# A change to a kernel

A Trainium2 kernel in Tile. Each change is traced through the code before it is run; then its result is given, and at the end why.

## The inputs

From the reference program:

~~~python
D_MODEL = 1024
BATCH = 1
SEQ = 512
DEPTH = 2
A_PATTERNS = ((128, 1), (512, 4), (2048, 16))
A_GROUPS = 3
A_HEADS = 8
A_HEAD_DIM = 64
A_WIDTH = A_HEADS * A_HEAD_DIM
A_BLOCK = 128
M_HEADS = 16
M_Q_LORA = 256
M_KV_LORA = 128
M_NOPE = 64
M_ROPE = 32
M_V = 64
M_WIDTH = M_HEADS * M_V
ROPE_THETA = 10000.0
Q_BLOCK = 128
REL_BUCKETS = 32
REL_MAX_DIST = 2048
N_BIAS_HEADS = A_GROUPS * A_HEADS
EPS = 1e-6
NEG_INF = -1e30
SPLIT_SIZES = (3 * A_GROUPS * A_WIDTH, A_WIDTH, M_Q_LORA, M_KV_LORA, M_ROPE, M_WIDTH, 2 * D_MODEL)
D_IN = sum(SPLIT_SIZES)
SPLIT_IDX = tuple(sum(SPLIT_SIZES[:i + 1]) for i in range(len(SPLIT_SIZES) - 1))
CONV_WIDTH = D_MODEL
CONV_K = 3
POOL_WIDTH = D_MODEL
POOL_GROUPS = 4
POOL_WINDOWS = (2, 4, 8, 16)
N_HEADS = 16
N_KV_HEADS = 4
HEAD_DIM = D_MODEL // N_HEADS
WINDOW = 128
BLOCK = 128
N_BUCKETS = 32
MAX_DISTANCE = 128
N_BRANCHES = 3
D_FF = -(-8 * D_MODEL // (3 * 256)) * 256
NEG_INF_2 = -1e30
Q_WIDTH = N_HEADS * HEAD_DIM
def setup_inputs(seed=0):
    out = dict(first_inputs(seed))
    for name, value in second_inputs(seed + 1).items():
        if name != "x":
            out[name + "_2"] = value
    return out
def setup_inputs(seed=0):
    import zlib
    import numpy as np
    out = dict(_drawn_inputs(seed))
    spreads = {}
    factors = {'b_ada': 8.0,
     'norm_g': 8.0,
     'q_norm_g': 8.0,
     'kv_norm_g': 8.0,
     'final_norm_g': 12.909,
     'pool_scale_2': 15.353,
     'attn_sink_2': 64.0,
     'g_ffn_2': 3.027,
     'g_final_2': 8.057,
     'g_mix_2': 2.85,
     'rel_bias_2': 6.016}
    for name, (base, spread) in spreads.items():
        noise = np.random.default_rng([zlib.crc32(name.encode()), seed]).standard_normal(out[name].shape)
        drawn = base * np.exp(spread * noise) if base else spread * noise
        out[name] = __import__('jax').numpy.asarray(drawn.astype(out[name].dtype))
    for name, factor in factors.items():
        out[name] = (out[name] * factor).astype(out[name].dtype)
    return out
~~~

## The kernel

This version passes the check below. Parts that the changes do not touch are left out, as marked.

~~~python
import numpy as np
import concourse.bacc as bacc
import concourse.bass as bass
import concourse.tile as tile
from concourse import mybir
from concourse.bass_utils import run_bass_kernel_spmd
from concourse.masks import make_identity
F32 = mybir.dt.float32
F32R = mybir.dt.float32r
BF16 = mybir.dt.bfloat16
I32 = mybir.dt.int32
AF = mybir.ActivationFunctionType
ALU = mybir.AluOpType
AX = mybir.AxisListType
P = 128
S = 512
D = 1024
KD = D // P
DEPTH = 2
# ... lines 20 to 29 left out
MM = 3500
MS = 300
BF = 5000
BT = 7000
BM = 7000
# ... lines 35 to 41 stand in the diff
DG = 2000
MG = 2000
FIRST = 24
EPS = 1e-6
AG, AH, AD = 3, 8, 64
AW = AH * AD
MH = 16
MLA_SCALE = 96 ** -0.5
O_Z = 3 * AG * AW
O_CQ = O_Z + AW
# ... lines 52 to 56 left out
B_K, B_V, B_GA, B_GP, B_GT = 5120, 5376, 5632, 6656, 7680
# ... lines 58 to 65 left out
def shape_constants():
    hot1 = np.zeros((33, NT1), np.float32)
# ... lines 68 to 75 left out
    hot2 = np.zeros((33, NT2), np.float32)
# ... lines 77 to 80 left out
    mask = np.zeros((P, 4 * P), np.float32)
    mask[:, 3 * P:] = np.where(np.arange(P)[None, :] <= np.arange(P)[:, None], 0.0, NEG)
    edge = np.ones((4, 16), np.float32)
    for g, w in enumerate(POOL_W):
        for t in range(w // 2):
            edge[g, t] = w / (t + w // 2)
        for t in range(S - w // 2 + 1, S):
            edge[g, 16 - (S - t)] = w / (S - t + w // 2)
    edge = np.broadcast_to(edge.reshape(1, 64), (P, 64))
    inv = (1.0 / np.power(np.float32(10000.0), np.arange(0, 32, 2, dtype=np.float32) / np.float32(32))).astype(np.float32)
    row = np.arange(P)
    freq = np.tile(inv, 8).reshape(P, 1)
    sign = np.where(row % 64 < 32, 1.0, -1.0).reshape(P, 1)
    parity = np.stack([row % 32 < 16, row % 32 >= 16], axis=1)
    small = np.ascontiguousarray(np.concatenate([mask, edge, freq, sign, parity], axis=1), np.float32)
# ... lines 96 to 102 stand in the diff
        self.end = None
def lay_out(get, cols, k0, k1):
    def lay(inputs):
        w = get(inputs)
        w = w[k0 * P:k1 * P][:, cols]
        return w.reshape(k1 - k0, P, -1).transpose(1, 0, 2).reshape(P, -1)
    return lay
class Order:
    def __init__(self):
        self.items, self.now = [], 0.0
    def put(self, it):
        for dep, lag in it.after:
            assert dep.end is not None
            self.now = max(self.now, dep.end + lag)
        self.now += it.cost
        it.end = self.now
        self.items.append(it)
    def add(self, items):
        for it in items:
            self.put(it)
    def weave(self, *streams, hold=0):
        total = [sum(i.cost for i in x) or 1 for x in streams]
        at, done = [0] * len(streams), [0.0] * (len(streams) - 1) + [float(hold)]
        while True:
            best = None
            for k, x in enumerate(streams):
                if at[k] == len(x):
                    continue
                it = x[at[k]]
                if any(dep.end is None for dep, _ in it.after):
                    continue
                wait = max([0.0] + [dep.end + lag - self.now for dep, lag in it.after])
                key = (wait, (done[k] + it.cost / 2) / total[k])
                if best is None or key < best[0]:
                    best = (key, k)
            if best is None:
                assert all(at[k] == len(x) for k, x in enumerate(streams))
                return
            k = best[1]
            it = streams[k][at[k]]
# ... lines 143 to 149 left out
class Kernel:
    RAW, HL, AHEAD = 4, 4, 3
# ... lines 152 to 158 left out
        self.hp = pool("hilo", self.HL)
# ... lines 160 to 168 left out
    def t(self, dt=F32, shape=(P, S)):
        return self.tp.tile(list(shape), dt, tag="t", name=self.name("t"))
    def ps(self):
        return self.psp.tile([P, S], F32, tag="ps", name=self.name("ps"))
    def small(self, n):
        return self.sp.tile([P, n], F32, tag=f"s{n}", name=self.name("sm"))
    def held(self, n, dt=F32, tag=None):
        return self.cp.tile([P, n], dt, tag=tag or f"held{n}", name=self.name("held"))
# ... lines 177 to 179 left out
    def split(self, y, shift=None, factor=None):
        nc = self.nc
        hi, lo = self.t(F32R), self.t(F32R)
        if factor is not None:
            nc.scalar.activation(hi, y, AF.Copy, scale=factor)
            nc.vector.scalar_tensor_tensor(lo, y, factor, hi.bitcast(F32), ALU.mult, ALU.subtract)
        elif shift is None:
            nc.scalar.copy(hi, y)
            nc.vector.tensor_tensor(lo, y, hi.bitcast(F32), ALU.subtract)
        else:
            nc.scalar.activation(hi, y, AF.Identity, bias=shift)
            nc.vector.scalar_tensor_tensor(lo, y, shift, hi.bitcast(F32), ALU.add, ALU.subtract)
        return hi, lo
    def splits(self, ys):
# ... lines 194 to 196 left out
        for hi, y in zip(his, ys):
            nc.scalar.copy(hi, y)
        for hi, lo, y in zip(his, los, ys):
            nc.vector.tensor_tensor(lo, y, hi.bitcast(F32), ALU.subtract)
# ... lines 201 to 206 left out
    def proj(self, get, cols, K, x, evac, m=P, step=8, grain=2, part=slice(0, S)):
        kt, out, box = K // P, [], {}
        for a in range(0, kt, step):
            b = min(kt, a + step)
            for c in range(a, b, grain):
                def fn(tiles, a=a, c=c, d=min(b, c + grain)):
                    if c == 0:
                        box["ps"] = self.ps()
                    if c == a:
                        box["w"], = tiles
                    ps, xs = box["ps"], x()
                    hi, lo = box["w"]
                    for k in range(c, d):
                        s = slice((k - a) * m, (k - a + 1) * m)
                        self.mm3(ps[:m, part], (hi[:, s], lo[:, s]), [v[:, part] for v in xs[k]], k == 0, k == kt - 1)
                    if d == kt:
                        evac(ps)
# ... lines 224 to 241 stand in the diff
                        mm(ps, lhsT=xh, rhs=hi[:, s], start=k == 0, stop=False)
                        mm(ps, lhsT=xl, rhs=hi[:, s], start=False, stop=False)
# ... lines 244 to 268 stand in the diff
        if acc is None:
            acc = self.t()
            nc.scalar.activation(acc, y, AF.Square)
            return acc
        sq = self.t()
        nc.scalar.activation(sq, y, AF.Square)
        (adder or nc.vector).tensor_tensor(acc, acc, sq, ALU.add)
        return acc
    def row_sums(self, acc, m=4):
        ps = self.ps()
        for j in range(m):
            self.nc.tensor.matmul(ps[:, j:j + 1], lhsT=acc[:, j * P:(j + 1) * P], rhs=self.ones[:, 0:1], start=True, stop=True)
        return ps
    def root(self, ps, n, by=None, m=4):
        nc = self.nc
        v, rc, e = (self.small(4)[:, 0:m] for _ in range(3))
        nc.vector.tensor_scalar(v, ps[:, 0:m], 1.0 / n, 0.0 if by is not None else EPS, ALU.mult, ALU.add)
        if by is not None:
            nc.vector.tensor_tensor(v, v, by, ALU.mult)
            nc.vector.tensor_tensor(v, v, by, ALU.mult)
            nc.vector.tensor_scalar(v, v, EPS, None, ALU.add)
        nc.scalar.activation(rc, v, AF.Sqrt)
        nc.vector.reciprocal(rc, rc)
        nc.vector.tensor_tensor(e, rc, rc, ALU.mult)
        nc.vector.tensor_tensor(e, e, v, ALU.mult)
        nc.vector.tensor_scalar(e, e, -0.5, 1.5, ALU.mult, ALU.add)
        nc.vector.tensor_tensor(rc, rc, e, ALU.mult)
        return rc
    def diagonal(self, rc, m=4):
        dg = self.t()[:, 0:m * P]
        self.nc.vector.tensor_tensor(
            dg.rearrange("p (j q) -> p j q", j=m), self.ident.unsqueeze(1).to_broadcast([P, m, P]),
            rc.unsqueeze(2).to_broadcast([P, m, P]), ALU.mult)
        return dg
    def spread(self, dg, out=None):
        if out is None:
            out = self.t()
        n = out.shape[-1]
        ps = self.ps()
        self.nc.tensor.matmul(ps[:, 0:n], lhsT=self.ones, rhs=dg, start=True, stop=True)
        self.nc.scalar.copy(out, ps[:, 0:n])
        return out
    def half_norm_items(self, l, half):
        st, nc = self.st, self.nc
# ... lines 313 to 315 left out
        def root(_):
            st["sums"] = self.diagonal(self.root(st["sums"], D, m=2), 2)
        def spread(_):
            if half == 0:
                st["r"] = self.t()
            self.spread(st.pop("sums"), st["r"][:, hs])
        def tiles(ks):
            def fn(_):
# ... lines 324 to 331 left out
                for k in ks:
                    nc.scalar.activation(st["h"][k][0][:, hs], ys[k], AF.Identity, bias=self.mod[l][:, k:k + 1])
                for k in ks:
                    hi, lo = st["h"][k]
                    nc.vector.scalar_tensor_tensor(lo[:, hs], ys[k], self.mod[l][:, k:k + 1], hi[:, hs].bitcast(F32), ALU.add, ALU.subtract)
                if half and ks[-1] == KD - 1:
                    st.pop("x"), st.pop("r"), st.pop("acc")
            return Item(0, fn)
        return [Item(60, stats), Item(0, root), Item(430, spread)] + [tiles((2 * i, 2 * i + 1)) for i in range(4)]
    def norm_items(self, acc, n, key):
        st = self.st
        def stats(_):
            st[key] = self.row_sums(st.pop(acc))
        def root(_):
            rc = st[key, "column"] = self.root(st[key], n)
            st[key] = self.diagonal(rc)
        def spread(_):
            st[key] = self.spread(st[key])
        a = Item(150, stats)
        b = Item(0, root, after=[(a, 500)])
        return [a, b, Item(860, spread, after=[(b, 3500)])]
    def two_norms_items(self):
        st = self.st
        def stats(_):
            st["r1"], st["r"] = self.row_sums(st.pop("acc")), self.row_sums(st.pop("acc2"))
        def root(_):
            r1 = self.root(st["r1"], D)
            r = self.root(st["r"], D, r1)
            self.nc.vector.tensor_tensor(r, r, r1, ALU.mult)
            st["r", "column"] = r
            st["r"], st["r1"] = self.diagonal(r), self.diagonal(r1)
        def spread(_):
            st["r"], st["r1"] = self.spread(st["r"]), self.spread(st["r1"])
        return [Item(300, stats), Item(0, root), Item(1720, spread)]
    def warm_sqrt(self, _):
        self.nc.scalar.activation(self.small(4), self.ones[:, 0:4], AF.Sqrt)
    def normed(self, y, g, r):
        out = self.t()
        self.nc.vector.scalar_tensor_tensor(out, y, g, r, ALU.mult, ALU.mult)
        return out
# ... lines 372 to 389 stand in the diff
        rows = [rows[:, 528 * i:528 * i + 528] for i in range(4)]
        self.kh = [x[:, 0:S] for x in rows]
# ... lines 392 to 402 stand in the diff
        return s
    def gated(self, out, s, y):
        self.nc.vector.scalar_tensor_tensor(out, s, 1.0, y, ALU.add, ALU.mult)
    def warm(self, n):
        ps = self.ps()
        for _ in range(n):
            self.nc.tensor.matmul(ps, lhsT=self.zeros[:, 0:P], rhs=self.zeros, start=True, stop=True)
    def setup_rest(self, _):
        nc, ap = self.nc, self.ap
        self.sm = self.const(list(ap["small"].shape))
        nc.gpsimd.dma_start(self.sm, ap["small"])
# ... lines 414 to 416 left out
        nc.gpsimd.dma_start(self.sink, ap["sink"].to_broadcast([P, DEPTH * 16]))
        self.pos = self.t(I32)
        nc.gpsimd.dma_start(self.pos, ap["positions"].to_broadcast([P, S]))
    def clear_pads(self, _):
        wide = self.held(D, F32R)
        self.st["nbias"] = self.load_bias2(0)
        self.spare = [wide[:, 0:S], wide[:, S:D], self.held(S, F32R)]
# ... lines 424 to 463 left out
    def bias_load(self, _):
# ... lines 465 to 477 left out
    def bias_tables(self, _):
# ... lines 479 to 485 left out
        self.rows1 = [self.dp.tile([8, P, w], F32, name=f"rows1{g}") for g, w in enumerate((N0, N1, N1))]
        for dst, r0, a, w in zip(self.rows1, (0, 8, 16), (0, N0, N0 + N1), (N0, N1, N1)):
            nc.gpsimd.dma_start(dst, self.dt1[r0:r0 + 8, a:a + w].unsqueeze(1).to_broadcast([8, P, w]))
    def bias_rows2(self, _):
        self.rows2 = self.dp.tile([16, P, NT2], F32, name="rows2")
        self.nc.gpsimd.dma_start(self.rows2, self.dt2.unsqueeze(1).to_broadcast([16, P, NT2]))
    def view(self, ap, offset, dims):
        return bass.AP(ap.tensor, ap.offset + offset, [list(d) for d in dims])
    def load_bias1(self, hp):
        nc = self.nc
        bt = self.bp.tile([P, 1024], F32, tag="bias", name=self.name("bias"))
        for h2 in range(2):
            h = 2 * hp + h2
            o = h2 * 512
            for p in range(4):
                nc.gpsimd.dma_start(bt[32 * p:32 * p + 32, o:o + 256], self.view(self.rows1[0], h * P * N0 + 127 + p * (N0 - 1), [[4 * (N0 - 1), 32], [1, 256]]))
            for g in (1, 2):
                nc.gpsimd.dma_start(bt[:, o + 128 + 128 * g:o + 256 + 128 * g], self.view(self.rows1[g], h * P * N1 + 127, [[N1 - 1, P], [1, P]]))
        return bt
    def load_bias2(self, j):
        nc = self.nc
        bt = self.bp.tile([P, 1024], F32, tag="bias", name=self.name("bias"))
        for h2 in range(2):
            nc.gpsimd.dma_start(bt[:, 384 * h2:384 * h2 + 384], self.view(self.rows2, (2 * j + h2) * P * NT2 + 127, [[NT2 - 1, P], [1, 384]]))
        return bt
    def ada_weights(self, l):
        mod = self.const([P, 24])
# ... lines 513 to 522 stand in the diff
        def lay(j):
            return lambda inputs: inputs["w_ada"][l][:, j * P:(j + 1) * P].T
        order = [j for k in range(8) for j in (8 + k, k)] + list(range(16, 24))
# ... lines 526 to 537 stand in the diff
        if l is not None:
            n //= DEPTH
            a += l * n
        return self.cols[:, a:a + n]
    def first_layer(self, l):
        nc = self.nc
        st = self.st
        get = lambda name: (lambda inputs: inputs[name][l])
        w_in = get("w_in")
        H = lambda: st["h"]
        rng = lambda a, n: slice(a, a + n)
        pv = lambda x: x.rearrange("f (i p) -> f p i", p=4)
        def norm_tile(k):
            def fn(_):
                if k == 0:
                    st["h"] = []
                self.ada_finish(l, slice(k, k + 1))
                y = self.normed(st["x"][k], self.gs[l][:, k:k + 1], st["r"])
# ... lines 556 to 563 stand in the diff
            st[f"cq{i}"] = y
            st["cqa"] = self.square_into(st.get("cqa"), y)
        def ckv_evac(ps):
            y = self.t()
            nc.scalar.copy(y, ps)
            st["ckv"] = y
            st["cka"] = self.square_into(None, y)
        def kr_evac(ps):
# ... lines 572 to 578 left out
        def latent_norm(_):
            r, g = st.pop("rq"), self.col("q_norm_g", l)
            st["cq"] = [self.split(self.normed(st.pop(f"cq{i}"), g[:, i:i + 1], r)) for i in range(2)]
            r = st.pop("rkv")
            st["ckvn"] = [self.split(self.normed(st.pop("ckv"), self.col("kv_norm_g", l), r))]
        kr = np.arange(32) + O_KR
        kr = np.tile(np.concatenate([kr[:16], kr[:16], kr[16:], kr[16:]]), 2)
# ... lines 586 to 592 stand in the diff
            (nc.scalar.copy if i % 2 else nc.vector.tensor_copy)(y, ps)
            st["v"][g, i] = y
        vals = []
        for g in range(AG):
            def x(g=g):
# ... lines 598 to 604 stand in the diff
                o = y.rearrange("f (b p i) -> f b p i", b=4, p=4)
                i = ps.rearrange("f (b i p) -> f b p i", b=4, p=4)
            elif g == 0:
                o, i = y, ps
            else:
                o, i = y.rearrange("f (p i) -> f p i", p=4), pv(ps)
            nc.scalar.activation(o, i, AF.Copy, scale=0.125 if what == 0 else 1.0)
            st["qk", hp, what, g] = y
        def qk(hp):
            out = []
            for g in range(AG):
                for what in range(2):
                    out += self.proj(w_in, rng((what * 3 + g) * AW + hp * P, P), D, H,
# ... lines 618 to 620 left out
            y = self.t()
            self.gated(y, self.sigmoid2(ps), ps)
            st[key] = y
        SEG = ((0, 256), (256, 384), (384, 512))
# ... lines 625 to 631 stand in the diff
                if b == 3:
                    last = l == DEPTH - 1 and hp == 3
                    if not last:
                        st["nbias"] = self.load_bias1((hp + 1) % 4)
                ml = st["ml", hp].rearrange("p (v g h b) -> p v g h b", v=2, g=3, h=2)
                nm = st["nm", hp].rearrange("p (g h b) -> p g h b", g=3, h=2)
                lo = 128 if b == 0 else 0
                seg = lambda g: slice(lo if g == 0 else SEG[g][0], SEG[g][1])
                pss = [self.ps(), self.ps()]
                for g in range(3):
                    q, k = st["qk", hp, 0, g], st["qk", hp, 1, g]
                    ks = slice(max(b - 1, 0) * P if g == 0 else b * P, (b + 1) * P)
                    for h2 in range(2):
                        rows = slice(64 * h2, 64 * h2 + 64)
                        nc.tensor.matmul(pss[h2][:, seg(g)], lhsT=q[rows, b * P:(b + 1) * P], rhs=k[rows, ks], start=True, stop=True)
                pr2 = self.pp.tile([P, 1280], F32, tag="p", name=self.name("p"))
                for h2 in range(2):
                    pr = st["pr", hp][h2, b] = pr2[:, 512 * h2:512 * h2 + 512]
                    for g in range(3):
                        s = seg(g)
                        nc.vector.tensor_tensor_reduce(
                            out=pr[:, s], in0=pss[h2][:, s], in1=st["bias"][:, 512 * h2 + s.start:512 * h2 + s.stop], scale=1.0, scalar=NEG,
                            op0=ALU.add, op1=ALU.max, accum_out=ml[:, 0, g, h2, b:b + 1])
                    nc.vector.tensor_scalar(nm[:, :, h2, b], ml[:, 0, :, h2, b], -1.0, None, ALU.mult)
                    for g in range(3):
                        s = seg(g)
                        nc.scalar.activation(pr[:, s], pr[:, s], AF.Exp, bias=nm[:, g, h2, b:b + 1], accum_out=ml[:, 1, g, h2, b:b + 1])
            return Item(1300, fn)
        def combine(hp):
            v5 = lambda x: x.rearrange("p (v g h b) -> p v g h b", v=2, g=3, h=2)
            v4 = lambda x: x.rearrange("p (g h b) -> p g h b", g=3, h=2)
            def gather(_):
                u = st["u", hp] = self.small(48)
# ... lines 665 to 697 left out
        def scale(hp, b):
            def fn(_):
                cv = st["cf", hp].rearrange("p (g h b) -> p g h b", g=3, h=2)
                lo = 128 if b == 0 else 0
                for h2 in range(2):
                    pr = st["pr", hp][h2, b]
                    for g in range(3):
                        s = slice(lo if g == 0 else SEG[g][0], SEG[g][1])
                        nc.vector.tensor_scalar(pr[:, s], pr[:, s], cv[:, g, h2, b:b + 1], None, ALU.mult)
            return Item(0, fn)
        def turn(hp, h2, b):
            def fn(_):
                pr = st["pr", hp].pop((h2, b))
                lo = 128 if b == 0 else 0
                ps = self.ps()
                for c in range(lo, 512, P):
                    nc.tensor.transpose(ps[:, c:c + P], pr[:, c:c + P], self.ident)
                pt = self.t()
                (nc.scalar.copy if h2 else nc.vector.tensor_copy)(pt[:, lo:], ps[:, lo:])
                st["pt", h2, b] = pt
            return Item(436, fn)
        def mix(hp, b):
            def fn(_):
                if b == 0:
                    st["po"] = self.ps()
                    nc.tensor.matmul(st["po"], lhsT=self.zeros[:, 0:P], rhs=self.zeros, start=True, stop=False)
# ... lines 724 to 727 left out
                for n, (g, blk, c, nat) in enumerate(todo):
                    for h2 in range(2):
                        rows = slice(64 * h2, 64 * h2 + 64)
# ... lines 731 to 736 left out
                    nc.vector.scalar_tensor_tensor(pv(y), po.rearrange("f (p i) -> f p i", p=4), 0.5, pv(st.pop(("z", hp))), ALU.mult, ALU.mult)
                    st["ya", hp] = self.split(y)
                    if hp == 3:
                        st["v"] = {}
# ... lines 741 to 750 stand in the diff
            head = vals[0:3] + nm[0:2] + [vals[3], first[0], nm[2], first[1], nm[3], first[2], nm[4], first[3], nm[5], vals[4], nm[6]]
            head += vals[5:8] + lat[1]
            vals = vals[8:]
        nq, nk = self.norm_items("cqa", 256, "rq"), self.norm_items("cka", 128, "rkv")
# ... lines 755 to 767 stand in the diff
        for hp in range(4):
            gate = self.proj(w_in, rng(O_Z + hp * P, P), D, H, lambda ps, hp=hp: z_evac(ps, ("z", hp)))
            fill += gate
            if hp < 3:
# ... lines 772 to 791 left out
            tm += f[:2] + [t[0, 0], t[1, 0]]
            for b in range(4):
                tm += f[b + 2:b + 3] + ([t[0, b + 1], t[1, b + 1]] if b < 3 else []) + [m[b]]
        self.first_rest(l, sc, tm, fill)
    def mla_values(self, l, half):
        st, nc = self.st, self.nc
        def x():
            hi, lo = st["ckvn"][0]
            return [[(hi[:, i * P:(i + 1) * P], lo[:, i * P:(i + 1) * P])] for i in range(4)]
        def evac(i, ps):
# ... lines 802 to 804 left out
        cols = np.concatenate([np.arange(64) + h * P + 64 for h in range(8 * half, 8 * half + 8)])
        return self.proj_rows(lambda inputs: inputs["w_ukv"][l], cols, 512, 128, x, evac, 1)
    def first_rest(self, l, sc, tm, fill):
        nc, st = self.nc, self.st
        add, weave = self.order.add, self.order.weave
        get = lambda name: (lambda inputs: inputs[name][l])
        w_in = get("w_in")
        H = lambda: st["h"]
        rng = lambda a, n: slice(a, a + n)
# ... lines 814 to 837 left out
        def heads(j):
            out = []
            if j % 2 == 0:
                cols = np.concatenate([np.arange(16) + h * 96 + o for p in (2 * j, 2 * j + 2) for o in (64, 80) for h in (p, p + 1)])
                out += self.proj(get("w_uq"), cols, 256, lambda: st["cq"], lambda ps: rope_evac(ps, j))
            cols = np.concatenate([np.arange(64) + h * 96 for h in (2 * j, 2 * j + 1)])
            out += self.proj(get("w_uq"), cols, 256, lambda: st["cq"], lambda ps: uq_evac(ps, j))
            cols = np.concatenate([np.arange(64) + h * P for h in (2 * j, 2 * j + 1)])
# ... lines 846 to 871 left out
            def fn(_):
                pr, sm = st["p", h], st["st", h]
                nc.vector.reciprocal(sm[:, 12:16], sm[:, 8:12])
                for b in range(4):
                    seg = pr[:, SEG[b]:SEG[b + 1]]
                    nc.vector.tensor_scalar(seg, seg, sm[:, 12 + b:13 + b], None, ALU.mult)
            return Item(0, fn)
        def turn(h, k):
            def fn(_):
                pr = st["p", h]
                ps = self.ps()
                for b in range(k, 4):
                    nc.tensor.transpose(ps[:, b * P:(b + 1) * P], pr[:, SEG[b] + k * P:SEG[b] + (k + 1) * P], self.ident)
                pt = self.t()
                (nc.scalar.copy if (h + k) % 2 else nc.vector.tensor_copy)(pt[:, k * P:], ps[:, k * P:])
                st["pt", h % 2, k] = pt
            return Item(109 * (4 - k), fn)
        def mix(j, k):
            def fn(_):
                if k == 0:
                    st["po"] = self.ps()
                po = st["po"]
                for h2 in range(2):
                    h = 2 * j + h2
                    nc.tensor.matmul(po[64 * h2:64 * h2 + 64, k * P:], lhsT=st["mv", h // 8, k][:, (h % 8) * 64:(h % 8) * 64 + 64],
                                     rhs=st["pt", h2, k][:, k * P:], start=k == 0, stop=k == 3)
                if k == 3:
                    y = self.t()
                    nc.vector.scalar_tensor_tensor(y, po, 0.5, st.pop(("mz", j)), ALU.mult, ALU.mult)
                    st["ym", j] = y
                    st.pop(("p", 2 * j)), st.pop(("p", 2 * j + 1))
# ... lines 903 to 914 left out
        fill, sc, tm = list(mv), [], []
        per = -(-len(out_a) // 6)
        for j in range(8):
# ... lines 918 to 923 left out
            if j == 1:
                vals = self.mla_values(l, 1)
# ... lines 926 to 950 left out
        weave(sc, tm, fill, hold=HOLDM)
# ... lines 952 to 988 left out
        def wo_half(ps, f, half):
# ... lines 990 to 995 left out
            for k in range(max(f - 1, 0), f if f < 7 else 8):
                sq = st["acc"][:, hs] if k == 0 else self.t()[:, hs]
                nc.scalar.activation(sq, st["xr"][k][:, hs], AF.Square)
                if k:
                    (nc.vector if k > 5 else nc.gpsimd).tensor_tensor(st["acc"][:, hs], st["acc"][:, hs], sq, ALU.add)
# ... lines 1001 to 1022 left out
    def ahead(self, x, gname, l, f):
# ... lines 1024 to 1026 left out
    def second_layer(self, l):
        nc, st = self.nc, self.st
        get = lambda name: (lambda inputs: inputs[name][l])
        w_in = get("w_in_2")
        H = lambda: st["h"]
        rng = lambda a, n: slice(a, a + n)
        HN = lambda: st["hn"]
        def norm(gname, wide, more):
            def tiles(ks):
                def fn(_):
                    if ks[0] == 0:
                        st["h"] = []
                    g = self.col(gname, l)
                    ys = [self.normed(st["x"][k], g[:, k:k + 1], st["r"]) for k in ks]
                    st["h"] += self.splits(ys)
                    if ks[-1] == KD - 1 and gname == "g_mix_2":
                        st["xd"] = self.dp.tile([P, KD * S], F32, name=self.name("xd"))
                        for i, x in enumerate(st.pop("x")):
                            nc.sync.dma_start(st["xd"][:, i * S:(i + 1) * S], x)
# ... lines 1046 to 1048 left out
            stats, root, spread = self.two_norms_items() if gname == "g_mix_2" and l == 0 else self.norm_items("acc", D, "r")
# ... lines 1050 to 1053 left out
        def k_evac(ps, i):
            y = self.t()
            nc.vector.tensor_tensor(y, ps, st["r"], ALU.mult)
            for u in range(2):
                n = 2 * i + u
                a, b = slice(64 * u, 64 * u + 64), slice(64 - 64 * u, 128 - 64 * u)
                hi, lo = self.t(F32R), self.spare[n] if n < 3 else self.t(F32R)
# ... lines 1061 to 1065 left out
        def v_evac(i, ps):
            y = self.t()
            nc.scalar.activation(y[:, 0:256], ps, AF.Copy, scale=st["r", "column"][:, i:i + 1])
            st["v", i] = y
# ... lines 1070 to 1087 left out
        vals = self.proj_rows(w_in, rng(B_V, 256), 256, D, rows, v_evac, 4)
        head = norm("g_mix_2", wide, [vals[:1], vals[1:], qp[2], qp[3]])
        LO, HI = (0, 0, 1, 2), (2, 3, 4, 4)
        SEG = (0, 256, 640, 1024, 1280)
        def scores(h, b):
            j, h2 = h // 2, h % 2
            def fn(_):
                if h2 == 0 and b == 0:
                    st["bias"] = st.pop("nbias") if "nbias" in st else self.load_bias2(j)
                if h2 == 1 and b == 3:
                    last = l == DEPTH - 1 and j == 7
# ... lines 1099 to 1108 left out
                qs, ks = slice(b * P, (b + 1) * P), slice(LO[b] * P, HI[b] * P)
# ... lines 1110 to 1123 left out
            def fn(_):
                pr, sm = st["p", h], st["st", h]
                nc.vector.tensor_tensor(sm[:, 12:16], sm[:, 12:16], sm[:, 8:12], ALU.add)
                nc.vector.reciprocal(sm[:, 12:16], sm[:, 12:16])
                for b in range(4):
                    seg = pr[:, SEG[b]:SEG[b + 1]]
                    nc.vector.tensor_scalar(seg, seg, sm[:, 12 + b:13 + b], None, ALU.mult)
            return Item(0, fn)
        def turn(h, k):
            def fn(_):
                pr = st["p", h]
                q0, q1 = max(k - 1, 0), min(k + 2, 4)
                ps = self.ps()
                for b in range(q0, q1):
                    c = SEG[b] + (k - LO[b]) * P
                    nc.tensor.transpose(ps[:, b * P:(b + 1) * P], pr[:, c:c + P], self.ident)
                pt = self.t()
                s = slice(q0 * P, q1 * P)
                (nc.scalar.copy if (h + k) % 2 else nc.vector.tensor_copy)(pt[:, s], ps[:, s])
                st["pt", h % 2, k] = pt
# ... lines 1144 to 1184 left out
        add, weave = self.order.add, self.order.weave
        add(([Item(0, self.clear_pads)] if l == 0 else []) + head)
        fill, sc, tm = [], [], []
# ... lines 1188 to 1210 left out
        weave(sc, tm, fill, hold=HOLDB)
# ... lines 1212 to 1217 left out
            def fn(_):
                st[to] = [self.split(st.pop((key, i))) for i in range(8)]
# ... lines 1220 to 1230 left out
        def u_evac(ps, f):
# ... lines 1232 to 1235 left out
            src, dst, reach = u, a, 1
            while reach < w:
                lo = 2 * reach - 1
                nc.gpsimd.tensor_tensor(dst[:, lo:], src[:, lo:], src[:, lo - reach:528 - reach], ALU.add)
                src, dst, reach = dst, (b if dst is a else a), 2 * reach
# ... lines 1241 to 1248 left out
            def fn(_):
                st["pl", f] = self.split(st["pl", f])
# ... lines 1251 to 1317 left out
            def fn(_):
                y = self.t()
                nc.vector.tensor_tensor(y, st.pop(("ua", f)), st.pop(("sa", f)), ALU.mult)
                st["g", f] = self.split(y)
# ... lines 1322 to 1329 left out
        wide = self.proj_wide(get("w_gu_2"), [0, P, DFF, DFF + P], HN, early)
        more = []
        for e, o in ((gate_ahead, 0), (up_ahead, DFF)):
            more += self.proj(get("w_gu_2"), rng(o + 2 * P, P), D, HN, lambda ps, e=e: e(ps, 2))
        out += [Item(0, drop)] + norm("g_ffn_2", wide, [more[:2], more[2:4], more[4:6], more[6:]])
        half = KF // 2
        for s in range(2):
            for f in range(max(s * half, 3), (s + 1) * half):
                if 3 <= f < 6:
                    out.append(join(f - 3))
                out += self.proj(get("w_gu_2"), rng(f * P, P), D, H, gate_evac)
                out += self.proj(get("w_gu_2"), rng(DFF + f * P, P), D, H, lambda ps, f=f: up_evac(ps, f))
            out += [Item(0, lambda _: st.pop("h"))] if s else []
            for f in range(8):
                out += [Item(0, self.warm_sqrt)] if f == 7 and s else []
                out += self.proj(lambda inputs, s=s: inputs["w_down_2"][l][s * half * P:(s + 1) * half * P], rng(f * P, P), half * P,
                                 lambda s=s: [st["g", s * half + k] for k in range(half)],
                                 lambda ps, f=f, s=s: add_evac(ps, f, s and ("g_mix_2", l + 1)), step=6)
# ... lines 1348 to 1352 left out
    def finish(self):
        st, nc = self.st, self.nc
        def fn(_):
            r = st.pop("r")
            for k in range(KD):
# ... lines 1358 to 1364 stand in the diff
        items = self.order.items
        for l in range(DEPTH):
            self.ada[l] = self.ada_weights(l)
# ... lines 1368 to 1374 stand in the diff
            self.second_layer(l)
        self.finish()
        return items
    def emit(self, items, chunks):
        nc = self.nc
        raw, tiles = {}, {}
        state = {"loaded": 0, "ready": 0, "chunk": -1}
        where = {}
        for c, (off, ws) in enumerate(chunks):
# ... lines 1384 to 1387 left out
        def load(c):
            off, ws = chunks[c]
            n = sum(w.n for w in ws)
            if c < FIRST and c % 10 < 4:
                r = self.pp.tile([P, 1280], F32, tag="p", name=self.name("raw"))
            elif c < FIRST and c % 10 > 7:
                r = self.bp.tile([P, 1024], F32, tag="bias", name=self.name("raw"))
            else:
                r = self.rp.tile([P, 1024], F32, tag="raw", name=self.name("raw"))
            nc.sync.dma_start(r[:, :n], self.view(self.ap["w"], off, [[n, P], [1, n]]))
            raw[c] = r
        def split(c):
            while state["loaded"] < min(len(chunks), max(c + self.RAW, min(c + 10, FIRST))):
                load(state["loaded"])
                state["loaded"] += 1
            n = sum(w.n for w in chunks[c][1])
            src = raw.pop(c)
            if chunks[c][1][0].use is not None:
                for w in chunks[c][1]:
                    o = where[id(w)][1]
                    w.use(src[:, o:o + w.n])
                return
# ... lines 1410 to 1416 stand in the diff
        for it in items:
# ... lines 1418 to 1424 stand in the diff
                split(state["ready"])
                state["ready"] += 1
            it.fn([tiles.pop(id(w)) for w in it.w if w.use is None])
COLS = {}
_at = 0
for _name, _n in (("b_ada", 48), ("norm_g", 16), ("q_norm_g", 4), ("kv_norm_g", 2), ("final_norm_g", 8), ("conv_w_2", 48),
# ... lines 1431 to 1433 left out
def columns(inputs):
    out = []
    for name in COLS:
        a = inputs[name]
        if name == "conv_w_2":
            a = a.reshape(DEPTH, 3, KD, P).transpose(3, 0, 2, 1)
# ... lines 1440 to 1443 left out
def kernel(**inputs):
    from contextlib import ExitStack
    inputs = {k: np.asarray(v) for k, v in inputs.items()}
    hot, small = shape_constants()
    arrays = {
        "x": np.ascontiguousarray(inputs["x"][0].T.reshape(KD, P, S).transpose(1, 0, 2).reshape(P, KD * S)),
# ... lines 1450 to 1454 left out
        "cols": columns(inputs),
        "hot": hot,
        "small": small,
    }
    nc = bacc.Bacc("TRN2", target_bir_lowering=False, num_devices=1)
    ap = {n: nc.dram_tensor(f"in_{n}_dram", a.shape, mybir.dt.from_np(a.dtype), kind="ExternalInput").ap() for n, a in arrays.items()}
    ap["out"] = nc.dram_tensor("out_0_dram", (P, KD * S), F32, kind="ExternalOutput").ap()
    with tile.TileContext(nc) as tc:
        with tc.manual_schedule(), ExitStack() as ctx:
            k = Kernel(nc, tc, ctx, ap)
            items = k.plan()
            chunks, off = [], 0
# ... lines 1467 to 1472 left out
            for at, ws in chunks:
                n = sum(w.n for w in ws)
                part = stream[at:at + P * n].reshape(P, n)
# ... lines 1476 to 1486 left out
~~~

## The check

Each version is built for the chip and then run in the instruction-level simulator with its race detector on. The run must end, and the outputs must be finite and agree with the reference within bounds. A version can fail by a data race, a semaphore race, a deadlock, NaN or inf, wrong values, a read of memory that it has not written, or a refusal by the build. The simulator fills memory that was never written with NaN and refuses most reads of bytes that still belong to an earlier tile. Tile gives a tile its slot at its first write; tiles of one tag take their slots in the order in which the code first writes them, while other ready work may be reordered; a deadlock over slots is found when the kernel is built.

## Change 1, to the kernel above

~~~diff
--- before.py
+++ after.py
@@ -35,7 +35,7 @@
 BS = 900
 HOLDM = 10000
 HOLDB = 6000
-WARM = 40, 8, 8
+WARM = 12, 10, 8, 8
 DQ = 2500
 MQ = 4500
 BQ = 2500
@@ -96,7 +96,7 @@
     return np.concatenate([hot1, hot2], axis=1), small
 class Weight:
     def __init__(self, n, lay, use=None):
-        self.n, self.lay, self.use, self.aside = n, lay, use, False
+        self.n, self.lay, self.use = n, lay, use
 class Item:
     def __init__(self, cost, fn, w=(), after=()):
         self.cost, self.fn, self.w, self.after = cost, fn, tuple(w), list(after)
@@ -224,18 +224,21 @@
                 w = [Weight((b - a) * m, lay_out(get, cols, a, b))] if c == a else []
                 out.append(Item((min(b, c + grain) - c) * 648 * (part.stop - part.start) // S, fn, w))
         return out
-    def proj_rows(self, get, cols, n, K, x, evac, step, blocks=(0, 1, 2, 3)):
+    def proj_rows(self, get, cols, n, K, x, evac, step, blocks=(0, 1, 2, 3), grain=None):
         kt, out, box = K // P, [], {}
-        for a in range(0, kt, step):
-            b = min(kt, a + step)
-            def fn(tiles, a=a, b=b):
-                if a == 0:
+        grain = grain or step
+        for a, c in [(a, c) for a in range(0, kt, step) for c in range(a, min(kt, a + step), grain)]:
+            e, b = min(kt, a + step), min(kt, a + step, c + grain)
+            def fn(tiles, a=a, b=b, c=c):
+                if c == 0:
                     box["ps"] = {i: self.ps() for i in blocks}
-                (hi, lo), = tiles
+                if c == a:
+                    box["w"], = tiles
+                hi, lo = box["w"]
                 xs = x()
                 for i in blocks:
                     ps = box["ps"][i][:, :n]
-                    for k in range(a, b):
+                    for k in range(c, b):
                         s = slice((k - a) * n, (k - a + 1) * n)
                         xh, xl = xs[i][k]
                         mm = self.nc.tensor.matmul
@@ -244,25 +247,29 @@
                         mm(ps, lhsT=xh, rhs=lo[:, s], start=False, stop=k == kt - 1)
                     if b == kt:
                         evac(i, ps)
-            out.append(Item((b - a) * len(blocks) * 648 * n // 512, fn, [Weight((b - a) * n, lay_out(get, cols, a, b))]))
+            w = [Weight((e - a) * n, lay_out(get, cols, a, e))] if c == a else []
+            out.append(Item((b - c) * len(blocks) * 648 * n // 512, fn, w))
         return out
-    def proj_wide(self, get, cols, x, evacs, part=slice(0, S), box=None):
+    def proj_wide(self, get, cols, x, evacs, part=slice(0, S), box=None, grain=2):
         last = part.stop == S
         out, box, n = [], {} if box is None else box, len(evacs)
         cols = np.concatenate([np.arange(a, a + P) if np.ndim(a) == 0 else a for a in cols])
-        for a in range(0, KD, 2):
-            def fn(tiles, a=a):
-                if a == part.start == 0:
+        for a, c in [(a, c) for a in range(0, KD, 2) for c in range(a, a + 2, grain)]:
+            def fn(tiles, a=a, c=c):
+                if c == part.start == 0:
                     box["ps"] = [self.ps() for _ in evacs]
-                (hi, lo), = tiles
+                if c == a:
+                    box["w"], = tiles
+                hi, lo = box["w"]
                 xs = x()
                 for i, ps in enumerate(box["ps"]):
-                    for k in (a, a + 1):
+                    for k in range(c, c + grain):
                         s = slice((k - a) * n * P + i * P, (k - a) * n * P + (i + 1) * P)
                         self.mm3(ps[:, part], (hi[:, s], lo[:, s]), [v[:, part] for v in xs[k]], k == 0, k == KD - 1)
-                    if a == KD - 2 and last:
+                    if c == KD - grain and last:
                         evacs[i](ps)
-            out.append(Item(2 * n * 648 * (part.stop - part.start) // S, fn, [Weight(2 * n * P, lay_out(get, cols, a, a + 2))]))
+            w = [Weight(2 * n * P, lay_out(get, cols, a, a + 2))] if c == a else []
+            out.append(Item(grain * n * 648 * (part.stop - part.start) // S, fn, w))
         return out
     def square_into(self, acc, y, adder=None):
         nc = self.nc
@@ -372,18 +379,20 @@
     def setup(self):
         nc, ap, st = self.nc, self.ap, self.st
         self.cb = self.held(D)
-        nc.sync.dma_start(self.cb, ap["c"].to_broadcast([P, D]))
+        row = [self.t(), self.t()]
+        for i in range(2):
+            nc.sync.dma_start(row[i][0:1, :], ap["c"][:, i * S:i * S + S])
         st["xd"] = ap["x"]
         st["x"] = [self.t() for _ in range(KD)]
         for k, x in enumerate(st["x"]):
             nc.sync.dma_start(x, ap["x"][:, k * S:(k + 1) * S])
-        nc.scalar.activation(self.cb, self.cb, AF.Silu)
         self.cols = self.const(list(ap["cols"].shape))
         nc.gpsimd.dma_start(self.cols, ap["cols"])
         self.ones = self.const([P, P])
         nc.vector.memset(self.ones, 1.0)
         self.zeros = self.const([P, S], BF16)
         nc.vector.memset(self.zeros, 0.0)
+        nc.scalar.activation(self.small(4), self.ones[:, 0:4], AF.Silu)
         self.ident = self.const([P, P])
         make_identity(nc, self.ident)
         rows = self.const([P, 4 * 528])
@@ -392,11 +401,32 @@
         self.pads, self.sums = rows[:2], rows[2:]
         self.npad = 0
         self.warm(WARM[0])
-        acc = None
-        for x in st["x"]:
-            acc = self.square_into(acc, x)
-        st["r"] = self.spread(self.diagonal(self.root(self.row_sums(acc), D)))
-        self.warm(WARM[1])
+        for i in range(2):
+            ps = self.ps()
+            nc.tensor.matmul(ps, lhsT=self.ones[0:1, :], rhs=row[i][0:1, :], start=True, stop=True)
+            nc.scalar.activation(self.cb[:, i * S:i * S + S], ps, AF.Silu)
+        self.warm_sqrt(None)
+        sums = st["r"] = self.ps()
+        nc.tensor.matmul(sums, lhsT=self.zeros[:, 0:P], rhs=self.zeros, start=True, stop=False)
+        sqs = []
+        for k, x in enumerate(st["x"]):
+            sqs.append(self.t())
+            if k < 5:
+                nc.vector.tensor_tensor(sqs[k], x, x, ALU.mult)
+            else:
+                nc.scalar.activation(sqs[k], x, AF.Square)
+        for k, sq in enumerate(sqs):
+            for j in range(4):
+                nc.tensor.matmul(sums[:, j:j + 1], lhsT=sq[:, j * P:(j + 1) * P], rhs=self.ones[:, 0:1], start=False, stop=k == KD - 1 and j == 3)
+    def first_norm(self):
+        st = self.st
+        def root(_):
+            self.warm(WARM[1])
+            st["r"] = self.diagonal(self.root(st["r"], D))
+        def spread(_):
+            st["r"] = self.spread(st["r"])
+            self.warm(WARM[2])
+        return [Item(0, root), Item(0, spread)]
     def sigmoid2(self, ps):
         s = self.t()
         self.nc.scalar.activation(s, ps, AF.Tanh, scale=0.5)
@@ -513,10 +543,6 @@
         self.mod[l] = mod
         def use(raw, j):
             junk = self.t(BF16, [P, D])
-            if l == 0 and j % 2 == 1 and j < 8:
-                self.nc.gpsimd.tensor_tensor(raw, raw, self.cb, ALU.mult)
-                self.nc.scalar.activation(junk, raw, AF.Copy, accum_out=mod[:, j:j + 1])
-                return
             self.nc.vector.tensor_tensor_reduce(
                 out=junk, in0=raw, in1=self.cb, scale=1.0, scalar=0.0,
                 op0=ALU.mult, op1=ALU.add, accum_out=mod[:, j:j + 1])
@@ -526,12 +552,14 @@
         return [Weight(D, lay(j), lambda raw, j=j: use(raw, j)) for j in order]
     def ada_finish(self, l, ks):
         nc, mod, b = self.nc, self.mod[l], self.col("b_ada", l)
+        g = self.col("norm_g", l)
         if ks.start == 0:
             self.gs[l] = self.const([P, 8])
-        gs = self.gs[l][:, ks]
+            nc.vector.scalar_tensor_tensor(self.gs[l], b[:, 8:16], 1.0, g, ALU.add, ALU.mult)
+        gs, tm = self.gs[l][:, ks], self.small(8)[:, ks]
         up = slice(ks.start + 8, ks.stop + 8)
-        nc.vector.scalar_tensor_tensor(gs, mod[:, up], 1.0, b[:, up], ALU.add, ALU.add)
-        nc.vector.tensor_tensor(gs, gs, self.col("norm_g", l)[:, ks], ALU.mult)
+        nc.vector.tensor_tensor(tm, mod[:, up], g[:, ks], ALU.mult)
+        nc.vector.tensor_tensor(gs, gs, tm, ALU.add)
         nc.vector.tensor_tensor(mod[:, ks], mod[:, ks], b[:, ks], ALU.add)
     def col(self, name, l=None):
         a, n = COLS[name]
@@ -556,8 +584,8 @@
                 st["h"].append(self.split(y, self.mod[l][:, k:k + 1]))
                 if k == KD - 1:
                     st.pop("x"), st.pop("r")
-            return Item(0, fn, self.ada[l][2 * k:2 * k + 2] if l == 0 else ())
-        head = [Item(0, self.setup_rest)]
+            return Item(0, fn, self.ada[l][max(2 * k, 1):2 * k + 2] if l == 0 else ())
+        head = []
         def cq_evac(ps, i):
             y = self.t()
             nc.scalar.copy(y, ps)
@@ -586,7 +614,7 @@
         lat, box = [], {}
         for part in [slice(0, S)] if l == 0 else [slice(0, 256), slice(256, S)]:
             lat.append(self.proj_wide(w_in, [O_CQ, O_CQ + P, O_CKV, kr], H,
-                                      [lambda ps, i=i: cq_evac(ps, i) for i in range(2)] + [ckv_evac, kr_evac], part, box))
+                                      [lambda ps, i=i: cq_evac(ps, i) for i in range(2)] + [ckv_evac, kr_evac], part, box, 2 if l else 1))
         st["v"] = {}
         def v_evac(g, i, ps):
             y = self.t()
@@ -598,7 +626,7 @@
                 return [[(hi[:, i * P:(i + 1) * P], lo[:, i * P:(i + 1) * P]) if g == 0 else (pv(hi)[:, i, :], pv(lo)[:, i, :])
                          for hi, lo in st["h"]] for i in range(4)]
             for blocks in ((0, 1), (2, 3)) if l and g == 0 else ((0, 1, 2, 3),):
-                vals += self.proj_rows(w_in, rng((6 + g) * AW, AW), AW, D, x, lambda i, ps, g=g: v_evac(g, i, ps), 2, blocks)
+                vals += self.proj_rows(w_in, rng((6 + g) * AW, AW), AW, D, x, lambda i, ps, g=g: v_evac(g, i, ps), 2, blocks, 2 if l or g else 1)
         def qk_evac(ps, hp, what, g):
             y = self.t()
             if g == 0 and what == 0:
@@ -625,7 +653,7 @@
         def scores(hp, b):
             def fn(_):
                 if b == 0:
-                    st["bias"] = self.load_bias1(hp) if hp == 0 and l == 0 else st.pop("nbias")
+                    st["bias"] = st.pop("nbias")
                     st["ml", hp] = self.small(48)
                     st["nm", hp] = self.small(24)
                     st["pr", hp] = {}
@@ -741,10 +769,14 @@
             return Item(1080, fn)
         add, weave = self.order.add, self.order.weave
         if l == 0:
-            for i in range(4):
-                vals[i].w[0].aside = True
-                head += [norm_tile(2 * i), norm_tile(2 * i + 1), vals[i], lat[0][i]]
-            vals = vals[4:]
+            root, spread = self.first_norm()
+            head = [Item(0, lambda _: None, self.ada[0][0:1]), root, spread]
+            for k in range(KD):
+                head += [norm_tile(k), vals[k], lat[0][k]]
+                if k == 1:
+                    head += [Item(0, self.setup_rest), Item(0, self.bias_load)]
+            head += [Item(1500, self.bias_tables)]
+            vals = vals[KD:]
         else:
             nm = self.half_norm_items(l, 1)
             first = lat[0]
@@ -755,13 +787,11 @@
         ready = Item(0, latent_norm)
         early = [Item(0, self.setup_rope)] if l == 0 else []
         add(head + vals[0:1] + [nq[0], nk[0], nq[1], nk[1]] + early + vals[1:3] + [nq[2], nk[2], ready, Item(0, kr_rope)])
-        if l == 0:
-            add([Item(0, self.bias_load)])
         add(vals[3:])
         first = qk(0)
         add(first[:12])
         if l == 0:
-            add([Item(4500, self.bias_tables)])
+            add([Item(0, lambda _: st.update(nbias=self.load_bias1(0)))])
         add(first[12:])
         done = {0: first[-1]}
         fill, sc, tm = [], [], []
@@ -1358,7 +1388,7 @@
                 y = self.t()
                 (nc.gpsimd if k % 4 == 3 else nc.vector).tensor_tensor(y, st["x"][k], r, ALU.mult)
                 nc.sync.dma_start(self.ap["out"][:, k * S:(k + 1) * S], y)
-        self.order.add([Item(0, lambda _: self.warm(WARM[2]))] + self.norm_items("acc", D, "r") + [Item(0, fn)])
+        self.order.add([Item(0, lambda _: self.warm(WARM[3]))] + self.norm_items("acc", D, "r") + [Item(0, fn)])
     def plan(self):
         self.st, self.mod, self.gs, self.ada = {}, {}, {}, {}
         self.order = Order()
@@ -1368,7 +1398,7 @@
         self.first_layer(0)
         rest = self.ada[0][16:] + self.ada[1]
         for n, w in enumerate(rest):
-            it = items[40 + 8 * n]
+            it = items[60 + 8 * n]
             it.w = it.w + (w,)
         self.first_layer(1)
         for l in range(DEPTH):
@@ -1410,7 +1440,7 @@
             hi = self.hp.tile([P, 1024], F32R, tag="hi", name=self.name("hi"))
             lo = self.hp.tile([P, 1024], F32R, tag="lo", name=self.name("lo"))
             nc.scalar.copy(hi[:, :n], src[:, :n])
-            (nc.gpsimd if chunks[c][1][0].aside else nc.vector).tensor_tensor(lo[:, :n], src[:, :n], hi[:, :n].bitcast(F32), ALU.subtract)
+            nc.vector.tensor_tensor(lo[:, :n], src[:, :n], hi[:, :n].bitcast(F32), ALU.subtract)
             for w in chunks[c][1]:
                 o = where[id(w)][1]
                 tiles[id(w)] = (hi[:, o:o + w.n], lo[:, o:o + w.n])
@@ -1418,7 +1448,7 @@
             last = max([where[id(w)][0] for w in it.w], default=state["chunk"])
             state["chunk"] = last
             ahead, splits = last, 0
-            while ahead + 1 < len(chunks) and splits < (1 if last + 1 < FIRST else self.AHEAD):
+            while ahead + 1 < len(chunks) and splits < (0 if last + 1 < FIRST else self.AHEAD - (last + 1 == FIRST)):
                 ahead += 1
                 splits += chunks[ahead][1][0].use is None
             while state["ready"] <= ahead:
~~~

### Trace

1. The diff, hunk by hunk.
- `WARM` goes from three entries to four; `Weight` loses `aside`.
- `proj_rows` and `proj_wide` gain `grain`. Weight tiles are kept in `box["w"]`, which touches the lifetimes of tags `hi` and `lo`.
- `setup`: `c` arrives as two one-partition rows (tag `t`), is broadcast by matmul and goes through Silu into `cb`. Sums of squares accumulate in one PSUM tile. `first_norm` is new.
- `use` loses its GpSimd branch; `ada_finish` is refactored with `small(8)`.
- `norm_tile` takes `max(2 * k, 1)`; `head` starts empty; `lat` and the g = 0 `vals` use grain 1 for layer 0.
- `scores` always pops `nbias`. The head is rebuilt, with `setup_rest` and `bias_load` after k = 1 and `bias_tables` after k = 7. `nbias` is set after `first[:12]`.
- `finish` uses `WARM[3]`; the `rest` index becomes `60 + 8 * n`; the lo split is always on vector; the split-ahead count changes.

2. WARM and aside. The printed uses are `WARM[0]` (12) in `setup`, `WARM[1]` (10) and `WARM[2]` (8) in `first_norm`, and `WARM[3]` (8) in `finish`. All four indices exist. The one printed reader of `aside` is replaced, and so is its writer.

3. `proj_rows` by hand, layer 0, g = 0: kt = 8, step 2, grain 1. The pairs are (0,0), (0,1), (2,2), ..., (6,7). For (0,1), e = 2 and b = 2; the function runs k = 1 with s = 512:1024 and takes no weight. For (6,7), b = 8 = kt, so stop is set and evac runs. Weights exist only where c == a, with width 1024. `mla_values` has kt = 1 and step 1: one item, as before. The step-4 call has grain 4, so c = a. `proj_wide` at grain 1 behaves alike: c = 7 = KD - 1 triggers evac. For layer 1 the box is shared between halves, but grain 2 makes c == a every time, so `box["w"]` is refilled before each use.

4. Does `x()` reach a missing `h`? In the head, `vals[k]` follows `norm_tile(k)`. At k = 0, `st["h"]` has one pair and only `xs[i][0]` is read. At k = 7 it has eight. The lat item is the same. This closes on `head += [norm_tile(k), vals[k], lat[0][k]]`.

5. Chunk numbers. k = 0: ada 8 is chunk 0, ada 0 is chunk 1, V is 2, L is 3. k = 1: 4 and 5. k = 2: 6, 7, V 8, L 9. k = 4: 12, 13, 14, 15. k = 6: 18, 19, V 20, L 21. k = 7: 22, 23. The total is 24 = `FIRST`. `ada[0][0:1]` plus `[1:2]` plus `[2:4]` and onward covers 16 weights once each. These assume one chunk per 1024-wide weight; the packing lines are left out.

6. Could hi/lo slots deadlock (HL = 4)? Below chunk 23 nothing is split ahead, so only the current V and L pair is live. At `norm_tile(7)` last = 23, last + 1 == FIRST, and `self.AHEAD - 1` = 2 splits are made, chunks 24 and 25. V3 and L3 are still needed by `vals[7]` and `lat[0][7]`: 2 + 2 = 4 slots. The next two items have no weights, so last stays 23 and no further split is made. When chunk 24 is consumed, chunks 26 and 27 are split after the last readers of V3 and L3. The subtraction of `(last + 1 == FIRST)` closes this exactly.

7. Raw slots. At split(c) loading stops at c + 10, so chunk c + 9 is the newest. Per ten there are 4 of tag `p`, 4 of `raw` and 2 of `bias`, unchanged. At c = 21 chunk 24 takes a `raw` slot, when 14 to 17 are already read. This closes.

8. PSUM banks in the head. V holds four tiles and L four from k = 0 to k = 7, eight banks in all. The setup tiles (sums, the `c` broadcasts, the spread, the warm tiles) have all their readers issued before `vals[0]`, so the later tiles can wait for them without a cycle. Between k = 1 and k = 2 stand `setup_rest` and `bias_load`. The printed part of `setup_rest` only starts DMAs and takes one `t`. The body of `bias_load` is left out: a PSUM tile there would find no bank free, but nothing printed shows one. `bias_tables` stands after `lat[0][7]`, when all but the `kr` tile are evacuated.

9. Setup matmuls. `row[i][0:1, :]` is written by DMA from `ap["c"][:, i*S:i*S+S]`; the old broadcast to [P, D] implies one row. `lhsT=self.ones[0:1, :]` and the rhs both start at partition 0, K = 1, M = 128, N = 512 fp32, one bank. `ones` is memset earlier. Only partition 0 of the row tile is read, so unwritten bytes are not touched. Silu from PSUM to SBUF on ScalarE is legal, and both halves of `cb` are written before chunk 0's `use`.

10. The accumulator `sums`. One `start=True` matmul of zeros covers all 512 columns and sets the bits; 32 matmuls with start=False then add to columns 0 to 3. The Trainium skill's PSUM page says a matmul without `first_mm` adds where the bit is set. No other start touches this bank, since each warm has its own `ps()`. Does the stop only at k = 7, j = 3 leave columns 0 to 2 open? The same page says `last_mm` has no observable effect on hardware. The simulator's handling can be judged by the MLA `mix`, where stop covers only `k * P:` at k = 3 and the whole `po` is read; that closes it. Values: column j holds the sum over eight tiles and 128 partitions, as `row_sums(acc)` gave.

11. `first_norm`. `root` reads `st["r"]` (PSUM) and leaves the diagonal; `spread` replaces it with the spread tile; `norm_tile(0)` reads that. `st.pop("r")` stays at k = 7. VectorE has one PSUM tensor input there.

12. `ada_finish`. At k = 0 `gs` = (b + 1)·g over eight columns; each call then adds `mod[up]`·g. This equals the old (mod + 1 + b)·g. `b[:, 8:16]` and g are eight wide (48/2 = 24, 16/2 = 8). `tm` is written and read on the same slice. `mod[:, 8 + k]` and `mod[:, k]` come from chunks of the same or an earlier item.

13. Bias. Item order is `bias_load`, `bias_tables` (writes `rows1`), then `load_bias1(0)` after `first[:12]`, then scores. hp = 0, b = 0 pops `nbias`; b = 3 sets the next; layer 0 hp = 3 sets the one for layer 1. Is there an unset pop? No: each pop has one prior set. The `bias` slots of chunks 18 and 19 are already read. If `bias_load` held `p` or `bias` tiles across the head it could meet chunks 18 to 23; its lines are left out, so nothing is concluded. In `t`, the head needs 8 x, 16 h, r, pos and a few temporaries, below what h, v and qk need together later.

14. `items[60 + 8 * n]` ends at 308. Layer 0 has 96 qk items, 16 gates and 16 MLA heads with score, turn and mix items, comfortably above 308 on a rough count. Items that unpack weights filter out those with `use`. Gate columns 16 to 23 arrive by item 116, before the output projections.

15. Weighing. No printed line gives a fault. The riskiest new access is the V/L weight pair held over two items beside the splits ahead, closed by `self.AHEAD - (last + 1 == FIRST)`; next is the moved `bias_load`, whose body is unseen and would fail as a slot deadlock if at all. The forecast is that the version passes.

Verdict before the run: it passes the check (chance of passing: 82 in 100).

### Result

The version passed the check. It also gave the right result on a Trainium2 chip.

## Why change 1 passed

A near version deadlocked:

~~~text
DeadlockException: Deadlock detected!
Tile hi151_625 (needed by I-627, InstTensorCopy from kernel.py::1442) is waiting for a slot of tag 'hi' of pool 'hilo' (bufs=4); all of that tag's slots are held by hi135_569, hi138_587, hi145_613, hi148_619.
Tile raw173_705 (needed by I-706, InstDMACopy from kernel.py::1427) is waiting for a slot of tag 'raw' of pool 'raw' (bufs=4); all of that tag's slots are held by raw142_607, raw144_611, raw147_617, raw150_623.
If the tiles on a line above must be live at the same time, raise bufs= for their tag or give some of them another tag.
  line 1492, in kernel: with tile.TileContext(nc) as tc:
~~~

From that version to this one:

~~~diff
--- before.py
+++ after.py
@@ -418,5 +418,5 @@
         for k, sq in enumerate(sqs):
             for j in range(4):
-                nc.tensor.matmul(sums[:, j:j + 1], lhsT=sq[:, j * P:(j + 1) * P], rhs=self.ones[:, 0:1], start=False, stop=k == KD - 1)
+                nc.tensor.matmul(sums[:, j:j + 1], lhsT=sq[:, j * P:(j + 1) * P], rhs=self.ones[:, 0:1], start=False, stop=k == KD - 1 and j == 3)
     def first_norm(self):
         st = self.st
@@ -1449,5 +1449,5 @@
             state["chunk"] = last
             ahead, splits = last, 0
-            while ahead + 1 < len(chunks) and splits < (0 if last + 1 < FIRST else self.AHEAD):
+            while ahead + 1 < len(chunks) and splits < (0 if last + 1 < FIRST else self.AHEAD - (last + 1 == FIRST)):
                 ahead += 1
                 splits += chunks[ahead][1][0].use is None
~~~

The tightest place is the `hi`/`lo` ring at the end of the new head. With `grain` 1 the last V and latent weight tiles are read both at k = 6 and at k = 7, so two slots of each tag stay held while the item of `norm_tile(7)` is emitted. By count its last chunk is 23, so `last + 1 == FIRST`. This version then splits `self.AHEAD - (last + 1 == FIRST)` = 2 chunks ahead: 2 + 2 = 4, the `bufs=4` of the message.

The near version split three there, which needs a fifth slot. Its message agrees: `hi151_625` waits while `hi135_569`, `hi138_587`, `hi145_613` and `hi148_619` hold the tag. The first two are likely the V and latent pair, the others the first two splits.

It is a cycle because `split` runs before `it.fn`. The third `nc.scalar.copy(hi[:, :n], src[:, :n])` stands in front of the ScalarE activation that makes `h[7]`, and the matmuls that would free the pair read `h[7]`. The `raw173_705` line is likely a follow-on, since raw tiles wait for that same stalled splitting.

The deciding rule, that a slot is reused only after its tile's last reader, comes from the message and the code. The other differing line, the `stop` flag, has no part in a slot deadlock.

The trace in hindsight. The forecast was right. Step 6 decided it: two held tiles plus two splits fill four slots, and the near version's message confirms that three splits do not fit. Step 7 is false in "At split(c) loading stops at c + 10, so chunk c + 9 is the newest": the code takes `max(c + self.RAW, min(c + 10, FIRST))`, so from c = 15 to c = 20 the newest is chunk 23, and from c = 21 it is c + 3. Its conclusion for chunk 24 stands. Step 5 assumed one chunk per weight, and steps 8 and 13 left the body of `bias_load` open. The pass settles the doubt about slots and banks there, and step 10's doubt about the single `stop`; the chip run also gave the right result.

To carry over. When a grain change makes a weight tile live over several items, count at each item the tiles still to be read plus the tiles split ahead before that item's own work, and compare with the tag's `bufs`, above all where the split-ahead depth switches, as at `FIRST`.
